# A change to a kernel

A Trainium2 kernel in raw Bass. Each change is traced through the code before it is run; then its result is given, and at the end why.

## The inputs

From the reference program:

~~~python
D_MODEL = 1024
BATCH = 1
SEQ = 1024
DEPTH = 1
CONV_WIDTH = D_MODEL // 2
RWKV_WIDTH = D_MODEL - CONV_WIDTH
RWKV_HEAD = 64
RWKV_HEADS = RWKV_WIDTH // RWKV_HEAD
CONV_K = 31
DECAY_LORA = 64
A_LORA = 64
GATE_LORA = 160
D_FF = 2816
FFN_CONV_K = 3
N_RWKV_IN = 3 * RWKV_WIDTH + DECAY_LORA + A_LORA + GATE_LORA
N_IN = 2 * CONV_WIDTH + N_RWKV_IN
RWKV_SPLITS = (RWKV_WIDTH, 2 * RWKV_WIDTH, 3 * RWKV_WIDTH,
               3 * RWKV_WIDTH + DECAY_LORA, 3 * RWKV_WIDTH + DECAY_LORA + A_LORA)
RMS_EPS = 1e-6
LN_EPS = 1e-5
LNX_EPS = 64e-5
DEPTH_2 = 2
HEAD_DIM = 64
ATTN_WIDTH = D_MODEL
N_Q_HEADS = ATTN_WIDTH // HEAD_DIM
N_KV_HEADS = N_Q_HEADS // 4
Q_PER_KV = N_Q_HEADS // N_KV_HEADS
KV_WIDTH = N_KV_HEADS * HEAD_DIM
WINDOW = 128
ATTN_BLOCK = 128
D_INNER = D_MODEL
SSM_HEAD_DIM = 64
N_SSM_HEADS = D_INNER // SSM_HEAD_DIM
N_SSM_GROUPS = 2
SSM_HEADS_PER_GROUP = N_SSM_HEADS // N_SSM_GROUPS
D_STATE = 128
CONV_WIDTH_2 = 4
CHUNK = 128
RMS_EPS_2 = 1e-5
def setup_inputs(seed=0):
    out = dict(first_inputs(seed))
    for name, value in second_inputs(seed + 1).items():
        if name != "x":
            out[name + "_2"] = value
    return out
def setup_inputs(seed=0):
    import zlib
    import numpy as np
    out = dict(_drawn_inputs(seed))
    spreads = {}
    factors = {'mix_post_g': 3.131,
     'conv_dw_b': 6.601,
     'conv_ln_g': 3.947,
     'conv_ln_b': 8.0,
     'w2': 4.409,
     'k_k': 4.347,
     'k_a': 3.777,
     'lnx_g': 5.781,
     'lnx_b': 8.0,
     'ffn_pre_g': 2.762,
     'ffn_post_g': 3.897,
     'ffn_dw_b': 6.919,
     'conv_b_2': 5.768,
     'd_skip_2': 2.752,
     'ssm_norm_w_2': 8.0,
     'sinks_2': 5.386}
    for name, (base, spread) in spreads.items():
        noise = np.random.default_rng([zlib.crc32(name.encode()), seed]).standard_normal(out[name].shape)
        drawn = base * np.exp(spread * noise) if base else spread * noise
        out[name] = __import__('jax').numpy.asarray(drawn.astype(out[name].dtype))
    for name, factor in factors.items():
        out[name] = (out[name] * factor).astype(out[name].dtype)
    return out
~~~

## The kernel

This version passes the check below. Parts that the changes do not touch are left out, as marked.

~~~python
from collections import namedtuple
from contextlib import ExitStack
import numpy as np
import concourse.bass as bass
from concourse import mybir
F32 = mybir.dt.float32
F32R = mybir.dt.float32r
ACT = mybir.ActivationFunctionType
ALU = mybir.AluOpType
AX = mybir.AxisListType.X
P = 128
T = 1024
D = 1024
TT = T // P
KT = D // P
# ... lines 16 to 20 left out
HD = 64
RH = CW // HD
LORA = 64
GLORA = 160
CH = 64
BLK = 16
D_FF = 2816
FT = D_FF // P
# ... lines 29 to 33 left out
DI = 1024
SH = DI // HD
SG = 2
# ... lines 37 to 39 left out
XT = XBC // P
# ... lines 41 to 85 left out
def alloc(m, ctx, name, shape, dtype=F32):
    m.tensors += 1
    return ctx.enter_context(m.nc.sbuf_tensor(f"{name}_sb{m.tensors}", shape, dtype))
# ... lines 89 to 94 left out
        self.ctx = ExitStack()
# ... lines 96 to 101 left out
    m.PS = m.ctx.enter_context(nc.psum_tensor("PS", [P, 8, 512], F32))
# ... lines 103 to 106 left out
    m.small = sb("small", [P, 64])
# ... lines 108 to 110 left out
    m.const = lambda name: m.consts[:, CONSTS[name][0]:CONSTS[name][0] + CONSTS[name][1]]
# ... lines 112 to 128 left out
class AdaRows:
    signals = "k_in0 k_in1 k_in2 k_in3 k_in4 k_in5 k_in6 k_in7 rows rows_out columns biased"
    def __init__(self, m, s, sub, slots, bank, row):
        self.m, self.s, self.sub, self.slots, self.bank, self.row = m, s, sub, slots, bank, row
        self.k_in = [s.k_in0, s.k_in1, s.k_in2, s.k_in3, s.k_in4, s.k_in5, s.k_in6, s.k_in7]
    def load(self, sp, k):
        at = 3 * D * self.sub
# ... lines 136 to 153 left out
    def finish(self, dve):
        m, s, i = self.m, self.s, self.sub
        dve.wait_ge(s.rows, 2)
        both = m.small[:, 32:32 + 2 * KT]
        turned = m.PS[:, self.bank, :].rearrange("p (c g a) -> p g c a", c=4, g=4)[:, :, :, 0]
# ... lines 159 to 168 left out
class NormedIn:
# ... lines 170 to 177 left out
        self.rstd, self.eps = m.small[:, TT:2 * TT], m.small[:, 2 * TT:2 * TT + 1]
        self.sums = m.small[:, 0:TT]
# ... lines 180 to 184 left out
    def sync(self, sp, first_weights=None):
# ... lines 186 to 198 left out
    def bank(self, n):
# ... lines 200 to 223 left out
    def scalar(self, act):
# ... lines 225 to 230 left out
        for k in range(TT):
# ... lines 232 to 236 left out
            nc.scalar.activation(self.rstd[:, k:k + 1], self.sums[:, k:k + 1], ACT.Sqrt, scale=1.0 / D,
                                 bias=self.eps).then_inc(s.rooted, 1)
# ... lines 239 to 241 left out
        for n in range(2 * KT):
            scale, shift = self.scale_shift(n)
# ... lines 244 to 246 left out
    def vector(self, dve):
# ... lines 248 to 257 left out
        for n in range(2 * KT):
            scale, shift = self.scale_shift(n)
# ... lines 260 to 276 left out
def half_product(m, pe, WH, WL, HH, HL, bank, half, ready=None):
# ... lines 278 to 284 left out
def in_projection(m, MIX, RKQ, V, LO, WA, G2, HH, HL, h):
    nc, t, PS = m.nc, m.t, m.PS
    with ExitStack() as ctx:
# ... lines 288 to 359 left out
        def _(act):
            h.scalar(act)
            act.wait_ge(s.om, 1)
            for n, (kind, i) in enumerate(jobs):
# ... lines 364 to 376 left out
                else:
                    r = rows((kind, i))
                    nc.scalar.activation(LO[0:r, i], bank2(m, pair(n), r), ACT.Identity,
                                         scale=om[0:r, 12 + i:13 + i]).then_inc(s.part, 1)
# ... lines 381 to 420 left out
def mixing_operands(m, MIX, RKQ, LO, WA, GM, G2, A, CS, PC, bonus, LB):
    nc, t, PS = m.nc, m.t, m.PS
    QW = 2 * P
    SLOTS = 3
    with ExitStack() as ctx:
# ... lines 426 to 442 left out
        eps = m.small[:, 0:1]
        both = m.small[:, 32:32 + 2 * KT]
# ... lines 445 to 472 left out
        def _(pe):
# ... lines 474 to 477 left out
            def spread(n, q, src, sem, count):
# ... lines 479 to 582 left out
        def _(act):
# ... lines 584 to 591 left out
            def exps(q):
# ... lines 593 to 647 left out
        def _(dve):
# ... lines 649 to 702 left out
            turned = PS[:, 5, :].rearrange("p (c g a) -> p g c a", c=4, g=4)[:, :, :, 0]
# ... lines 704 to 720 left out
def rwkv_recurrence(m, RKQ, V, A, PC, LO, G2, bonus, MIX, LB):
    nc, t, PS = m.nc, m.t, m.PS
    with ExitStack() as ctx:
# ... lines 724 to 731 left out
        S = alloc(m, ctx, "state", [P, 3, CT, HD])
        st = alloc(m, ctx, "stats", [P, 2, 4, RH])
# ... lines 734 to 779 left out
        count, filled, emptied, before, last_in, done = {"act": 0, "dve": 0}, {}, {}, {}, {}, 0
# ... lines 781 to 797 left out
        half = lambda c: slice(c * CH, (c + 1) * CH)
# ... lines 799 to 805 left out
        def _(pe):
# ... lines 807 to 814 left out
            for k, g, name, eng, banks in plan:
# ... lines 816 to 942 left out
                elif name == "YX":
                    pe.wait_ge(s.pe, filled[k, g, "S1"])
                    for f in range(CT):
                        for c in range(2):
                            last = pe.matmul(PS[half(c), b0, hcol(2 * f + 1 - c)], RKQ[feat(1 - c), f, chunk(c)],
                                             state(k, c)[feat(1 - c), f], start=False, stop=True,
                                             skip_group_check=True)
# ... lines 950 to 958 left out
        def _(act):
# ... lines 960 to 967 left out
            def turned(key, b0):
                act.wait_ge(s.pe, filled[key])
                nc.scalar.copy(MIX_Y[:, :, unit_cols(key[0])], PS[:, b0, :].rearrange("p (q c) -> p q c", q=CT)
                               ).then_inc(s.act, 1)
# ... lines 972 to 1015 left out
        def _(pool):
# ... lines 1017 to 1026 left out
            ident = m.const("ident_heads").unsqueeze(1).to_broadcast([P, RH, CH])
# ... lines 1028 to 1044 left out
        def _(dve):
# ... lines 1046 to 1069 left out
            for k, g, name, eng, banks in plan:
# ... lines 1071 to 1096 left out
                elif name == "MT":
                    ident = m.const("ident_heads").unsqueeze(1).unsqueeze(1).to_broadcast([P, 2, CT, HD])
# ... lines 1099 to 1117 left out
def out_projection(m, tiles, w, GM, X, dst):
    nc, t, PS = m.nc, m.t, m.PS
    with ExitStack() as ctx:
# ... lines 1121 to 1130 left out
        ss, rstd, eps = m.small[:, 0:TT], m.small[:, TT:2 * TT], m.small[:, 2 * TT:2 * TT + 1]
# ... lines 1132 to 1174 left out
        def _(act):
            def part(n):
# ... lines 1177 to 1179 left out
                if q >= CT and not g:
                    i = q - CT
                    nc.scalar.activation(tiles[q], tiles[q], ACT.Silu, scale=m.col("conv_ln_g", i),
                                         bias=m.col("conv_ln_b", i)).then_inc(s.gate, 1)
# ... lines 1184 to 1224 left out
def up_projection(m, MID, HH, HL, h):
    nc, t, PS = m.nc, m.t, m.PS
    with ExitStack() as ctx:
# ... lines 1228 to 1276 left out
        def _(act):
            h.scalar(act)
            with act.Fori(0, FT // 2) as i:
                for j in range(2):
                    act.wait_ge(s.mid, i * 2 + j + 1)
                    for c in range(2):
                        ch = i * 2 + (j + c * FT)
                        act.wait_ge(s.tile_done, i * 4 + 2 * j + c + 1 + 2)
                        nc.scalar.activation(Z[:, c], bank2(m, 2 * j + c), ACT.Identity,
                                             scale=col("ffn_w", i * 6 + (j + c * FT) * 3 + 2), bias=col("ffn_b", ch)
# ... lines 1287 to 1313 left out
def down_projection(m, MID, GM, src, dst, ahead):
    nc, t, PS = m.nc, m.t, m.PS
    SLOTS, LAST = 5, 4
    with ExitStack() as ctx:
# ... lines 1318 to 1328 left out
        ss, base, rstd, eps = (m.small[:, 2 * i * TT:2 * (i + 1) * TT] for i in range(4))
        eps = eps[:, 0:1]
# ... lines 1331 to 1347 left out
        def _(pool):
            for i in range(len(steps)):
# ... lines 1350 to 1354 left out
                nc.gpsimd.tensor_tensor(WL[:, i % SLOTS], RAW[:, i % 2], WH[:, i % SLOTS], ALU.subtract
                                        ).then_inc(s.split, 1)
        @block.tensor
        def _(pe):
# ... lines 1359 to 1364 left out
            for i in range(2 * FT - LAST):
                pe.wait_ge(s.split, i + 1)
                pe.wait_ge(s.low, i + 1)
                for k in range(TT):
                    if i == FT:
                        pe.wait_ge(s.moved, k + 1)
# ... lines 1371 to 1378 left out
            pe.wait_ge(s.split, 2 * FT)
# ... lines 1380 to 1385 left out
        def _(act):
            def high(i):
                if i >= SLOTS:
                    act.wait_ge(s.used, i - SLOTS + 1)
                nc.scalar.copy(MH[:, i % SLOTS], MID[:, steps[i][1]]).then_inc(s.high, 1)
            for i in range(FT):
                high(i)
            for k in range(TT):
                act.wait_ge(s.prod, k + 1)
                nc.scalar.copy(F[:, k], PS[:, k, :]).then_inc(s.moved, 1)
# ... lines 1396 to 1399 left out
            act.wait_ge(s.eps, 1)
            act.wait_ge(s.moved, TT)
            act.wait_ge(s.low, 2 * FT)
            junk = MID[:, TT, 0:NH]
            for k in range(TT):
                if k:
                    act.wait_ge(s.sq, k)
                nc.scalar.activation(junk, F[:, k], ACT.Square, accum_out=ss[:, k:k + 1]).then_inc(s.sq, 1)
            act.wait_ge(s.sq, TT)
            nc.scalar.activation(base[:, 0:TT], ss[:, 0:TT], ACT.Identity, scale=1.0 / D, bias=eps).then_inc(s.based, 1)
            act.wait_ge(s.based, 1)
            for k in range(TT):
# ... lines 1412 to 1416 left out
                nc.scalar.activation(rstd[:, k:k + 1], ss[:, TT + k:TT + k + 1], ACT.Sqrt, scale=1.0 / D,
                                     bias=base[:, k:k + 1]).then_inc(s.rooted, 1)
        @block.vector
        def _(dve):
            v = nc.vector
            v.memset(eps, RMS_EPS).then_inc(s.eps, 1)
            for i, (half, q) in enumerate(steps):
                dve.wait_ge(s.high, i + 1)
                v.tensor_tensor(ML[:, i % SLOTS], MID[:, q], MH[:, i % SLOTS], ALU.subtract).then_inc(s.low, 1)
            dve.wait_ge(s.x_in, 16)
            dve.wait_ge(s.moved, TT)
            dve.wait_ge(s.sq, TT)
            for k in range(TT):
                scaled = MID[:, TT + 1 + k % 2]
                dve.wait_ge(s.rooted, k + 1)
# ... lines 1432 to 1446 left out
class TurnedIn:
# ... lines 1448 to 1452 left out
    def tensor(self, pe, half):
        m, s = self.m, self.s
        for n in range(half * KT, half * KT + KT):
# ... lines 1456 to 1461 left out
            last.then_inc(s.turned, 1)
    def ready(self, pe, half, k):
        pe.wait_ge(self.s.low, half * KT + k + 1)
    def scalar(self, act):
        for n in range(2 * KT):
            act.wait_ge(self.s.turned, n + 1)
# ... lines 1468 to 1473 left out
class StepSizes:
# ... lines 1475 to 1480 left out
        self.sums, self.ends = m.PS[:, 0, 0:TT * SH], m.PS[:, 2, 0:TT * SH]
    def sync(self, sp):
        sp.dma_start(self.rows[:, 0], self.dt_bias.to_broadcast([P, SH])).then_inc(self.s.par_in, 16)
        sp.dma_start(self.rows[:, 1], self.a_log.to_broadcast([P, SH])).then_inc(self.s.par_in, 16)
    def scalar_raw(self, act):
# ... lines 1486 to 1491 left out
        nc.scalar.activation(self.tmp[:, 1], self.tmp[:, 0], ACT.Exp, scale=-1.0).then_inc(s.e, 1)
# ... lines 1493 to 1497 left out
    def scalar_ends(self, act):
# ... lines 1499 to 1503 left out
        act.wait_ge(s.turned, 1)
# ... lines 1505 to 1532 left out
    def tensor_sums(self, pe):
        pe.wait_ge(self.s.chain, 5 + 2 * 7 + 3)
        pe.matmul(self.sums, self.m.const("tri"), self.DA[:], start=True, stop=True).then_inc(self.s.sums, 1)
    def tensor_ends(self, pe):
        pe.wait_ge(self.s.acs, 1)
        pe.matmul(self.ends, self.m.const("minus_last"), self.NA[:], start=True, stop=True).then_inc(self.s.last, 1)
        pe.transpose(self.m.PS[:, 3, 0:TT * SH], self.NA[:], self.m.const("ident")).then_inc(self.s.turned, 1)
def projections_and_attention(m, layer, w, sinks, HH, HL, x, step, attn_d, xbc_d, gate_d, primed):
    nc, t, PS = m.nc, m.t, m.PS
    G4 = 4
    with ExitStack() as ctx:
        KH = alloc(m, ctx, "k", [P, 4, T])
        V = alloc(m, ctx, "v", [P, TT, KVW])
# ... lines 1546 to 1548 left out
        ST = alloc(m, ctx, "staged", [P, 2, T])
# ... lines 1550 to 1578 left out
        before = {job: sum(o[0] in ("xbc", "zs") for o in staged[:j] if slot[o] == slot[job])
# ... lines 1580 to 1589 left out
        def _(sp):
            step.sync(sp)
            sp.dma_start(SK[:], sinks.to_broadcast([P, QH])).then_inc(s.sink_in, 16)
            for n, (kind, i) in enumerate(jobs):
                if n >= 3:
                    sp.wait_ge(s.split, n - 2)
# ... lines 1596 to 1609 left out
        def _(pe):
            def half_tile(n, half):
                if half == 0:
                    pe.wait_ge(s.split, n + 1)
                    if n >= 2:
                        free(pe, n - 2)
                bank = 2 * pair(n) + half
# ... lines 1617 to 1640 left out
            def turn(u):
                g, nb = units[u]
                pe.wait_ge(s.probs, u + 1)
                for a in range(2):
                    if a == 0 and nb == 0:
                        pe.sem_inc(s.turned, 1)
# ... lines 1647 to 1651 left out
                    last.then_inc(s.turned, 1)
# ... lines 1653 to 1663 left out
            for n, job in enumerate(first):
# ... lines 1665 to 1668 left out
                if job[0] == "dt":
# ... lines 1670 to 1674 left out
                    last.then_inc(s.small, 1)
                if job == ("q", 0):
# ... lines 1677 to 1681 left out
                    last.then_inc(s.small, 1)
# ... lines 1683 to 1700 left out
        def _(pool):
            def split(n):
                raw = RAW[:, n % 3] if n else primed.raw
                if n:
                    pool.wait_ge(raw_in[n % 3], 16 * (n // 3 + (n % 3 > 0)))
                else:
                    pool.wait_ge(primed.ahead_in, 16)
                if n >= 2:
                    pool.wait_ge(s.tile, n - 1)
                nc.gpsimd.tensor_copy(WH[:, n % 2], raw).then_inc(s.wchain, 1)
                pool.wait_ge(s.wchain, n + 1)
                nc.gpsimd.tensor_tensor(WL[:, n % 2], raw, WH[:, n % 2], ALU.subtract).then_inc(s.split, 1)
# ... lines 1713 to 1723 left out
        def _(act):
# ... lines 1725 to 1732 left out
            def evacuate(n):
# ... lines 1734 to 1736 left out
                if kind in ("v", "dt", "xbc", "zs"):
                    st = ST[:, slot[kind, i]]
                    if before[kind, i]:
                        act.wait_ge(stage[slot[kind, i]], 16 * before[kind, i])
                    elif kind in ("dt", "xbc", "zs"):
                        act.wait_ge(s.small, 1 if kind == "dt" else 2)
# ... lines 1743 to 1754 left out
                elif kind in ("v", "dt"):
                    nc.scalar.copy(st, src).then_inc(s.act_free, 1)
                elif kind == "zs":
                    nc.scalar.activation(st, src, ACT.Silu).then_inc(s.act_free, 1)
                    act.wait_ge(s.act_free, act_jobs.index((kind, i)) + 1)
                    store((kind, i))
                else:
                    ch = layer * XT + i
                    nc.scalar.activation(st, src, ACT.Identity, bias=m.col("conv_b_2", ch),
                                         scale=m.col("conv_w_2", ch * CK2 + CK2 - 1)).then_inc(s.tap, 1)
# ... lines 1765 to 1772 left out
            def exps(u):
                g, nb = units[u]
                act.wait_ge(s.neg, u + 1)
                nc.scalar.activation(ES[:, u % 2], ES[:, u % 2], ACT.Exp).then_inc(s.exps, 1)
                for i in range(G4):
                    p = SC[:, u % 2, i, lo(nb):2 * P]
                    nc.scalar.activation(p, p, ACT.Exp, bias=NM[:, u % 2, i:i + 1],
                                         accum_out=DN[:, u % 2, i:i + 1]).then_inc(s.exps, 1)
            def move0(u):
# ... lines 1782 to 1784 left out
                act.wait_ge(s.turned, 2 * u + 1)
# ... lines 1786 to 1789 left out
            for n in range(F - 1):
                evacuate(n)
                if jobs[n] == ("dt", 0):
                    act.wait_ge(s.small, 1)
                    nc.scalar.copy(V[:], PS[:, 0:4, :].rearrange("p a b -> p (a b)").rearrange(
                        "p (l c) -> p l c", l=TT)).then_inc(s.small_free, 1)
                if jobs[n] == ("q", 0):
                    act.wait_ge(s.small, 2)
# ... lines 1798 to 1819 left out
        def _(dve):
            do = Chain(dve, s.chain)
            v = nc.vector
            def bias(u):
# ... lines 1824 to 1827 left out
                if u >= 2:
                    dve.wait_ge(s.turned, 2 * (u - 1))
# ... lines 1830 to 1839 left out
            def move1(u):
                dve.wait_ge(s.turned, 2 * u + 2)
# ... lines 1842 to 1844 left out
            def inverse(u):
                dve.wait_ge(s.exps, 5 * u + 5)
                do(v.tensor_tensor(DN[:, u % 2], DN[:, u % 2], ES[:, u % 2], ALU.add))
                v.reciprocal(RD[:, u % 2], DN[:, u % 2]).then_inc(s.rden, 1)
            def taps(n):
# ... lines 1850 to 1853 left out
                ch, st = layer * XT + i, ST[:, slot[kind, i]]
                for tap in range(1, CK2):
                    ins = v.scalar_tensor_tensor(out=st[:, tap:T], in0=bank2(m, pair(n))[:, 0:T - tap],
                                                 scalar=m.col("conv_w_2", ch * CK2 + CK2 - 1 - tap),
                                                 in1=st[:, tap:T], op0=ALU.mult, op1=ALU.add)
# ... lines 1859 to 1861 left out
            def gate(u):
# ... lines 1863 to 1873 left out
            for u in range(N + 1):
                if u < N:
                    bias(u)
# ... lines 1877 to 1880 left out
                if u:
                    taps(F + u - 1)
                    gate(u - 1)
def state_space_and_mix(m, layer, d_skip, xbc_d, gate_d, rows_d, attn_d, y_d, src, w, ln_g, ln_b, dst, ahead,
                        DT, A, NA, EI, DE, CD):
    nc, t, PS, X = m.nc, m.t, m.PS, m.HT
    GW = DI // SG
    SLOTS, WS = 3, 9
    UNITS, FREE = 4 * TT, 2 * TT + 2
    with ExitStack() as ctx:
        RS = alloc(m, ctx, "inverse_rms", [P, 2, HD])
        XB = alloc(m, ctx, "xbc", [P, 2, XT, P])
        ZS = alloc(m, ctx, "z_gate", [P, KT, P])
        YT = alloc(m, ctx, "y_turned", [P, 2, KT, P])
        E = alloc(m, ctx, "decays", [P, SLOTS, SH, P])
        XDT = alloc(m, ctx, "x_dt", [P, DI])
        XDE = alloc(m, ctx, "x_dt_decayed", [P, DI])
# ... lines 1898 to 1904 stand in the diff
        AL = alloc(m, ctx, "attn_low", [P, 2, KT, P], F32R)
        RAW = alloc(m, ctx, "w_raw", [P, 4, NH])
        WH = alloc(m, ctx, "w_high", [P, WS, NH], F32R)
        WL = alloc(m, ctx, "w_low", [P, WS, NH], F32R)
        Y, S = YS[:, 0:2], YS[:, 2:4]
        raw = YS[:].rearrange("p a (b n) -> p (a b) n", n=NH)
        LN, junk = E[:, 2].rearrange("p (a h) n -> p a (h n)", a=2), XDT[:]
        sums = m.small[:, 0:2 * TT].rearrange("p (a b) -> p a b", a=2)
# ... lines 1913 to 1919 stand in the diff
        x_in, aa_in, raw_in, y_out = [s.x_in0, s.x_in1, s.x_in2], [s.aa_in0, s.aa_in1], [s.raw0, s.raw1, s.raw2, s.raw3], [s.y_out0, s.y_out1]
        first_in = [s.first_in0, s.first_in1]
        block = ctx.enter_context(nc.Block())
# ... lines 1923 to 1932 stand in the diff
        def slot_empty(eng, i):
            j, q = (i - WS) // KT, (i - WS) % KT
            if q == KT - 1:
                eng.wait_ge(s.prod, TT * (j + 1))
            else:
                eng.wait_ge(s.piece, (KT - 1) * j + q + 1)
        heads = lambda pair: PS[:, pair, :].rearrange("p a (h c) -> p (a h) c", c=HD)
        tiles = lambda pair: PS[:, pair, :].rearrange("p a (b c) -> p (a b) c", b=4)
        chunk = lambda ap: ap.rearrange("k p t -> p k t")
        part = lambda h: slice(h % 2 * HD, (h % 2 + 1) * HD)
        turned = lambda h: PS[part(h), 2 + h // 8, h % 8 // 2 * P:(h % 8 // 2 + 1) * P]
        by_tile = lambda ap: ap.rearrange("p (k n) -> p k n", k=KT)
        @block.sync
        def _(sp):
            def rows(c):
                sp.dma_start(E[:, c % SLOTS], rows_d[c * SH:(c + 1) * SH].unsqueeze(0).to_broadcast([P, SH, P])
                             ).then_inc(row_in[c % SLOTS], 16)
            def rate_rows(c):
                if c >= 2:
                    sp.wait_ge(s.yo_out, c - 1)
                pairs = rows_d[c * SH:(c + 1) * SH].rearrange("(q a) t -> a q t", a=2)
                for a in range(2):
                    sp.dma_start(ER[part(a)], pairs[a:a + 1].to_broadcast([HD, KT, P])).then_inc(s.er_in, 16)
            def inputs(c):
                sp.dma_start(XB[:, c % 2], chunk(xbc_d[:, :, cols(c)])).then_inc(xb_in[c % 2], 16)
            def gates(c):
                if c:
                    sp.wait_ge(s.gate, c)
# ... lines 1961 to 1979 left out
            sp.dma_start(skip[:], d_skip.to_broadcast([P, SH])).then_inc(s.skip_in, 16)
# ... lines 1981 to 1992 left out
            residual(2)
            for c in range(TT):
                if c and c + 1 < TT:
                    rate_rows(c + 1)
                sp.wait_ge(s.yd, c + 1)
                if c + 3 < TT:
# ... lines 1999 to 2004 stand in the diff
                if c + 1 < TT:
                    gates(c + 1)
                for i in {0: range(KT + 4, WS + 4), 2: range(WS + 4, WS + KT + 4),
                          6: range(WS + KT + 4, WS + 2 * KT + 4)}.get(c, ()):
                    weights(i)
            store(TT - 1)
            sp.dma_start(LN[:, 0], ln_g.to_broadcast([P, D])).then_inc(s.ln_in, 16)
            sp.dma_start(LN[:, 1], ln_b.to_broadcast([P, D])).then_inc(s.ln_in, 16)
            if ahead:
                ahead.load(sp)
            for i in range(WS + 2 * KT + 4, 4 * KT):
# ... lines 2016 to 2021 left out
        def _(pe):
            pieces = [(u, q) for u in range(UNITS) for q in range(KT)]
            def fill(n):
                for _ in range(n):
                    u, q = pieces.pop(0)
                    k = u % TT
# ... lines 2028 to 2034 stand in the diff
                            pe.wait_ge(s.wfirst, i + 1)
                        else:
                            pe.wait_ge(s.wsplit, i - KT + 1)
                    for a, b in ((AH, WH), (AH, WL), (AL, WH)):
                        last = pe.matmul(PS[:, bank(u), :], a[:, u % 2, q], b[:, i % WS],
                                         start=q == 0 and a is AH and b is WH, stop=q == KT - 1 and a is AL)
# ... lines 2041 to 2044 left out
            def b_and_cb(c):
                pe.wait_ge(xb_in[c % 2], 16 * (c // 2 + 1))
                if c:
                    pe.wait_ge(s.moved, c)
                    pe.wait_ge(s.cb, c)
                for g in range(SG):
                    pe.transpose(PS[:, B_BANK, g * P:(g + 1) * P], XB[:, c % 2, KT + g], m.const("ident"))
                for g in range(SG):
                    last = pe.matmul(PS[:, B_BANK, (2 + g) * P:(3 + g) * P], XB[:, c % 2, KT + g],
                                     XB[:, c % 2, KT + SG + g], start=True, stop=True)
                last.then_inc(s.b, 1)
            def x_turned(c):
                if c:
                    pe.wait_ge(s.st_out, c)
                for q in range(KT):
                    last = pe.transpose(PS[:, q // 4, (q % 4) * P:(q % 4 + 1) * P], XB[:, c % 2, q], m.const("ident"))
                last.then_inc(s.x, 1)
            def from_state(c):
                pe.wait_ge(s.st_out, c)
                pe.wait_ge(s.y, c)
                for h in range(SH):
                    last = pe.matmul(turned(h), S[:, c % 2, h * HD:(h + 1) * HD], XB[:, c % 2, KT + SG + h // 8],
                                     start=True, stop=True)
                last.then_inc(s.yo, 1)
            def to_state(c):
                pe.wait_ge(s.moved, c + 1)
                pe.wait_ge(s.xde, c + 1)
                for g in range(SG):
                    last = pe.matmul(PS[:, g, :], BC[:, c % 2, g * P:(g + 1) * P], XDE[:, g * GW:(g + 1) * GW],
                                     start=True, stop=True)
                last.then_inc(s.st, 1)
            def within(c):
# ... lines 2077 to 2092 stand in the diff
                if c:
                    pe.wait_ge(s.normed, c)
                for q in range(KT // SG):
# ... lines 2096 to 2102 stand in the diff
            def spread(c):
                pe.wait_ge(s.inverse, c + 1)
# ... lines 2105 to 2111 stand in the diff
                        pe.wait_ge(s.spread, 2 * c + 1)
            b_and_cb(0)
            x_turned(0)
            fill(2 * KT)
            for c in range(TT):
                if c + 1 < TT:
                    b_and_cb(c + 1)
                fill(1)
                if c:
                    from_state(c)
                fill(2)
# ... lines 2123 to 2133 left out
                if c:
                    spread(c - 1)
                fill(6)
            pe.wait_ge(s.y, TT)
            pe.wait_ge(s.xde, TT)
# ... lines 2139 to 2141 left out
            spread(TT - 1)
            fill(len(pieces))
        @block.gpsimd
        def _(pool):
            def split(i):
                pool.wait_ge(raw_in[i % 4], 16 * (i // 4 - KT // 4 + 1))
                piece = RAW[:, i % 4]
                if i >= WS:
                    slot_empty(pool, i)
                nc.gpsimd.tensor_copy(WH[:, i % WS], piece).then_inc(s.wchain, 1)
                pool.wait_ge(s.wchain, i - KT + 1)
                nc.gpsimd.tensor_tensor(WL[:, i % WS], piece, WH[:, i % WS], ALU.subtract).then_inc(s.wsplit, 1)
            def grow(c):
                pool.wait_ge(s.st_out, c)
                if c >= 2:
# ... lines 2157 to 2171 stand in the diff
        def _(act):
            def load(u):
                if u < UNITS:
                    state, _, k = unit(u)
                    if state:
                        act.wait_ge(y_out[k % 2], 16 * (k // 2 + 1))
# ... lines 2178 to 2190 left out
            def norm(k):
# ... lines 2192 to 2194 left out
                nc.scalar.activation(junk, X[:, k], ACT.Square, bias=minus_mean[:, k:k + 1],
                                     accum_out=squares[:, k:k + 1]).then_inc(s.squared, 1)
                act.wait_ge(s.squared, TT + k + 1)
                nc.scalar.activation(rstd[:, k:k + 1], squares[:, k:k + 1], ACT.Sqrt, scale=1.0 / D, bias=ln_eps
                                     ).then_inc(s.root, 1)
            def move(c):
                act.wait_ge(s.b, c + 1)
                if c >= 2:
                    act.wait_ge(s.st, c - 1)
                nc.scalar.copy(BC[:, c % 2, 0:2 * P], PS[:, B_BANK, 0:2 * P]).then_inc(s.moved, 1)
            def rates(c):
                act.wait_ge(s.er_in, 32 * c)
                nc.scalar.activation(ER[:], ER[:], ACT.Exp, scale=-1.0).then_inc(s.rates, 1)
            def floors(c):
                e = E[:, c % SLOTS]
                act.wait_ge(row_in[c % SLOTS], 16 * (c // SLOTS + 1))
                for h in range(SH):
                    at = c * SH + h
                    nc.scalar.activation(e[:, h], e[:, h], ACT.Relu, bias=A[:, at:at + 1]).then_inc(s.floored, 1)
            def exps(c):
                e = E[:, c % SLOTS]
                act.wait_ge(s.floored, SH * (c + 1))
                nc.scalar.activation(e, e, ACT.Exp, scale=-1.0).then_inc(s.exps, 1)
            def square(c):
                act.wait_ge(s.gate, c + 1)
                if c:
                    act.wait_ge(s.ss, c)
                nc.scalar.activation(by_tile(Y[:, c % 2]), YT[:, c % 2], ACT.Square).then_inc(s.squared, 1)
            def root(c):
# ... lines 2224 to 2230 stand in the diff
            high(0)
            for i in range(KT):
                first(i)
            high(1)
            act.wait_ge(s.kept, 1)
            floors(0)
            high(2)
            exps(0)
# ... lines 2239 to 2241 left out
            exps(1)
            for c in range(TT):
# ... lines 2244 to 2250 left out
                else:
                    high(a + 2)
                    rates(1)
# ... lines 2254 to 2257 left out
                if c and c + 1 < TT:
                    rates(c + 1)
                if c + 2 < TT:
                    exps(c + 2)
            square(TT - 1)
            high(FREE + 1)
            root(TT - 1)
            act.wait_ge(s.kept, 4)
            act.wait_ge(s.yd, TT)
            for u in range(FREE + 2, UNITS):
# ... lines 2268 to 2273 left out
        def _(dve):
# ... lines 2275 to 2278 left out
            def add(u):
                state, half, k = unit(u)
                if u < TT and k in RESIDUAL:
                    dve.wait_ge(x_in[RESIDUAL.index(k)], 16)
                dve.wait_ge(s.prod, u + 1)
                x = X[:, k, half * NH:(half + 1) * NH]
                if state:
                    v.scalar_tensor_tensor(out=x, in0=x, scalar=1.0, in1=PS[:, bank(u), :], op0=ALU.mult, op1=ALU.add,
                                           accum_out=sums[:, half, k:k + 1]).then_inc(s.added, 1)
                else:
                    v.scalar_tensor_tensor(out=x, in0=x, scalar=ALPHA, in1=PS[:, bank(u), :], op0=ALU.mult, op1=ALU.add
                                           ).then_inc(s.added, 1)
# ... lines 2291 to 2308 left out
            def masked(c):
                dve.wait_ge(s.moved, c + 1)
                if c >= 2:
                    dve.wait_ge(s.masked, 2 * c - 2)
                v.tensor_tensor(BC[:, c % 2, 2 * P:4 * P].rearrange("p (g n) -> p g n", g=SG),
                                PS[:, B_BANK, 2 * P:4 * P].rearrange("p (g n) -> p g n", g=SG),
                                m.const("tri").unsqueeze(1).to_broadcast([P, SG, P]), ALU.mult).then_inc(s.cb, 1)
            def weigh(c):
                dve.wait_ge(s.exps, c + 1)
                dve.wait_ge(s.cb, c + 1)
                for g in range(SG):
                    e = E[:, c % SLOTS, 8 * g:8 * g + 8]
                    cb = BC[:, c % 2, (2 + g) * P:(3 + g) * P].unsqueeze(1).to_broadcast([P, SH // SG, P])
                    v.tensor_tensor(e, e, cb, ALU.mult).then_inc(s.masked, 1)
            def inputs(c):
                dve.wait_ge(s.x, c + 1)
                if c:
                    dve.wait_ge(s.yd, c)
                    dve.wait_ge(s.st, c)
                v.tensor_tensor(by_head(XDT[:]), heads(X_ST), wide(DT, c), ALU.mult).then_inc(s.xdt, 1)
                v.tensor_tensor(by_head(XDE[:]), heads(X_ST), wide(DE, c), ALU.mult).then_inc(s.xde, 1)
            def gate(c):
                dve.wait_ge(s.y, c + 1)
                dve.wait_ge(s.z_in, 16 * (c + 1))
                if c >= 2:
                    dve.wait_ge(y_out[c % 2], 16 * (c // 2))
                v.tensor_tensor(YT[:, c % 2], by_tile(Y[:, c % 2]), ZS[:], ALU.mult).then_inc(s.gate, 1)
            def invert(c):
                dve.wait_ge(s.rooted, c + 1)
                v.reciprocal(RS[:, c % 2], RS[:, c % 2]).then_inc(s.inverse, 1)
            def normalise(c):
                dve.wait_ge(s.spread, 2 * c + 2)
# ... lines 2341 to 2347 stand in the diff
            v.tensor_tensor(DE[:], DE[:], DT[:], ALU.mult).then_inc(s.kept, 1)
            v.memset(ln_eps, LN_EPS).then_inc(s.kept, 1)
            v.memset(sums, 0.0).then_inc(s.kept, 1)
            dve.wait_ge(s.kept, 2)
            masked(0)
            low(0)
            for i in range(KT):
                first(i)
            low(1)
            inputs(0)
            add(0)
# ... lines 2359 to 2367 stand in the diff
            for c in range(TT):
                y = Y[:, c % 2]
                a = 2 * c + 2
                if c:
                    add(a - 1)
                low(a + 1)
# ... lines 2374 to 2382 stand in the diff
                    if c:
                        dve.wait_ge(s.grown, c)
                        v.tensor_tensor(after, after, PS[:, X_ST, :].rearrange("p a b -> p (a b)"), ALU.add
                                        ).then_inc(s.st_out, 1)
                    else:
                        dve.wait_ge(s.wfirst, KT)
                        v.tensor_copy(after, PS[:, X_ST, :].rearrange("p a b -> p (a b)")).then_inc(s.st_out, 1)
                if c + 1 < TT:
                    masked(c + 1)
                if c and c + 1 < TT:
# ... lines 2393 to 2407 stand in the diff
                else:
                    weigh(1)
                gate(c)
            add(FREE - 1)
            low(FREE + 1)
            add(FREE)
            invert(TT - 1)
            low(FREE + 2)
            add(FREE + 1)
            normalise(TT - 1)
            for u in range(FREE + 2, UNITS):
# ... lines 2419 to 2427 left out
def first_block(m, gate, x_mid, dst, ahead):
    nc, t = m.nc, m.t
    with ExitStack() as whole:
        GM = [gate, on_the_right(m, whole, "gate", [P, D])[:]]
        with ExitStack() as mixing:
            MIX = alloc(m, mixing, "mix", [P, CT, T])
            V = alloc(m, mixing, "values", [P, CT, T])
# ... lines 2435 to 2456 left out
            tiles = [V[:, q] for q in range(CT)] + [MIX[:, q] for q in range(CT)]
            out_projection(m, tiles, t.w_out, GM[0], alloc(m, mixing, "x_tokens", [P, TT, D]), x_mid)
# ... lines 2459 to 2465 left out
def second_layer(m, i, src, dst, primed, after):
    t = m.t
    row = lambda ap: ap[i:i + 1]
    scratch = lambda name, tiles: m.nc.dram_tensor(f"{name}_{i}", (tiles, P, T), F32, kind="Internal").ap()
# ... lines 2470 to 2544 left out
~~~

## The check

Each version is built for the chip and then run in the instruction-level simulator with its race detector on. The run must end, and the outputs must be finite and agree with the reference within bounds. A version can fail by a data race, a semaphore race, a deadlock, NaN or inf, wrong values, a read of memory that it has not written, or a refusal by the build. The simulator fills memory that was never written with NaN and refuses most reads of bytes that still belong to an earlier tile.

## Change 1, to the kernel above

~~~diff
--- before.py
+++ after.py
@@ -1898,7 +1898,8 @@
         YS = alloc(m, ctx, "y_and_state", [P, 4, DI])
         ER = alloc(m, ctx, "rates", [P, KT, P])
         BC = alloc(m, ctx, "b_and_cb", [P, 2, 512])
-        SKIP = alloc(m, ctx, "skip_diagonal", [P, KT, P])
+        FS = alloc(m, ctx, "from_state", [P, KT, P])
+        skip_col = alloc(m, ctx, "skip_columns", [P, KT])
         skip = alloc(m, ctx, "skip_rows", [P, SH])
         AA = alloc(m, ctx, "attn_raw", [P, 2, KT, P])
         AH = alloc(m, ctx, "attn_high", [P, 2, KT, P], F32R)
@@ -1913,7 +1914,7 @@
         minus_mean, rstd, squares = (m.small[:, i * TT:(i + 1) * TT] for i in range(2, 5))
         eps, ln_eps = m.small[:, 40:41], m.small[:, 41:42]
         s = phase(m, "skip_in row_in0 row_in1 row_in2 xb_in0 xb_in1 z_in x_in0 x_in1 x_in2 aa_in0 aa_in1 raw0 raw1 raw2 raw3 "
-                     "b x yo st yd ss spread er_in rates kept cb moved small xdt xde yo_out st_out y gate grown floored exps masked "
+                     "b x yo st yd ss spread er_in rates kept cb moved small skipped joined xdt xde yo_out st_out y gate grown floored exps masked "
                      "squared rooted inverse normed y_out0 y_out1 high low prod added "
                      "first_in0 first_in1 wfirst whigh wchain wsplit piece ln_in centre root chain out stored")
         row_in, xb_in = [s.row_in0, s.row_in1, s.row_in2], [s.xb_in0, s.xb_in1]
@@ -1923,10 +1924,10 @@
         by_head = lambda ap: ap.rearrange("p (h c) -> p h c", h=SH)
         wide = lambda ap, c: ap[:, c * SH:(c + 1) * SH].unsqueeze(2).to_broadcast([P, SH, HD])
         cols = lambda c: slice(c * P, (c + 1) * P)
-        X_ST, YO_YD, B_BANK, OUT = slice(0, 2), slice(2, 4), 4, 5
-        bank = lambda u: OUT if u < FREE else (u - FREE) % 4
+        X_ST, YO_YD, B_BANK, NORM = slice(0, 2), slice(2, 4), 4, 6
+        bank = lambda u: 5 + 2 * (u % 2) if u < FREE else (u - FREE) % 4
         RESIDUAL = [0, 1, 4, TT]
-        before = lambda u: u if u < FREE else u - 3
+        before = lambda u: u - 1 if u < FREE else u - 3
         def unit(u):
             part, k = u // TT, u % TT
             return part // 2, part % 2, k
@@ -1999,6 +2000,7 @@
                     rows(c + 3)
                 if c + 2 < TT:
                     sp.wait_ge(s.x, c + 1)
+                    sp.wait_ge(s.skipped, c + 1)
                     inputs(c + 2)
                 if c:
                     store(c - 1)
@@ -2028,7 +2030,7 @@
                     i = u // TT * KT + q
                     if q == 0:
                         pe.wait_ge(s.low, u + 1)
-                        if u and before(u):
+                        if before(u) > 0:
                             pe.wait_ge(s.added, before(u))
                     if k == 0:
                         if i < KT:
@@ -2077,16 +2079,10 @@
                 pe.wait_ge(s.xdt, c + 1)
                 if c:
                     pe.wait_ge(s.yo_out, c)
-                else:
-                    pe.wait_ge(s.small, 2)
-                for q in range(KT):
-                    pe.matmul(PS[:, 2 + q // 4, (q % 4) * P:(q % 4 + 1) * P], SKIP[:, q], XB[:, c % 2, q],
-                              start=q % 4 == 0, stop=False, skip_group_check=True)
                 for h in range(SH):
                     if h % 8 == 0:
                         pe.wait_ge(s.masked, 2 * c + h // 8 + 1)
-                    last = pe.matmul(turned(h), XDT[:, h * HD:(h + 1) * HD], E[:, c % SLOTS, h], start=False, stop=True,
-                                     skip_group_check=True)
+                    last = pe.matmul(turned(h), XDT[:, h * HD:(h + 1) * HD], E[:, c % SLOTS, h], start=True, stop=True)
                 last.then_inc(s.yd, 1)
             def square_sums(c):
                 pe.wait_ge(s.squared, c + 1)
@@ -2096,7 +2092,7 @@
                     for r in range(4):
                         g, a = r // 2, r % 2
                         at = (g * (KT // SG) + q) * P + a * HD
-                        last = pe.matmul(PS[32 * r:32 * r + 32, 6, 0:HD], m.const("ones")[:, 0:32],
+                        last = pe.matmul(PS[32 * r:32 * r + 32, NORM, 0:HD], m.const("ones")[:, 0:32],
                                          Y[:, c % 2, at:at + HD], start=q == 0,
                                          stop=q == KT // SG - 1)
                 last.then_inc(s.ss, 1)
@@ -2105,7 +2101,7 @@
                 for a in range(2):
                     for g in range(SG):
                         r = slice(32 * (2 * g + a), 32 * (2 * g + a) + 32)
-                        last = pe.matmul(PS[:, 6 + g, a * HD:(a + 1) * HD], m.const("headpick")[r, 0:P], RS[r, c % 2],
+                        last = pe.matmul(PS[:, NORM, (1 + g) * P + a * HD:(1 + g) * P + (a + 1) * HD], m.const("headpick")[r, 0:P], RS[r, c % 2],
                                          start=True, stop=True)
                     last.then_inc(s.spread, 1)
                     if a == 0:
@@ -2157,15 +2153,26 @@
                     pool.wait_ge(s.yo, c - 1)
                 nc.gpsimd.tensor_tensor(by_head(S[:, (c + 1) % 2]), by_head(S[:, c % 2]), wide(CD, c), ALU.mult
                                         ).then_inc(s.grown, 1)
+            def skip_term(c):
+                pool.wait_ge(xb_in[c % 2], 16 * (c // 2 + 1))
+                if c >= 2:
+                    pool.wait_ge(s.ss, c - 1)
+                nc.gpsimd.tensor_tensor(by_tile(Y[:, c % 2]), XB[:, c % 2, 0:KT],
+                                        skip_col[:].unsqueeze(2).to_broadcast([P, KT, P]), ALU.mult).then_inc(s.skipped, 1)
             pool.wait_ge(s.wfirst, KT)
+            pool.wait_ge(s.small, 2)
+            skip_term(0)
             for i in range(KT, WS):
                 split(i)
-            for c in range(1, 4):
+            skip_term(1)
+            for c in range(1, TT - 1):
                 grow(c)
-            for i in range(WS, WS + KT):
-                split(i)
-            for c in range(4, TT - 1):
-                grow(c)
+                if c > 1:
+                    skip_term(c)
+                if c == 3:
+                    for i in range(WS, WS + KT):
+                        split(i)
+            skip_term(TT - 1)
             for i in range(WS + KT, 4 * KT):
                 split(i)
         @block.scalar
@@ -2224,7 +2231,7 @@
                 act.wait_ge(s.ss, c + 1)
                 if c >= 2:
                     act.wait_ge(s.spread, 2 * c - 2)
-                nc.scalar.activation(RS[:, c % 2], PS[:, 6, 0:HD], ACT.Sqrt, scale=1.0 / GW, bias=eps).then_inc(s.rooted, 1)
+                nc.scalar.activation(RS[:, c % 2], PS[:, NORM, 0:HD], ACT.Sqrt, scale=1.0 / GW, bias=eps).then_inc(s.rooted, 1)
             load(0)
             load(1)
             move(0)
@@ -2341,7 +2348,7 @@
                 for q in range(KT):
                     h = YT[:, c % 2, q]
                     ins = v.scalar_tensor_tensor(out=h, in0=h, scalar=m.col("norm_w_2", layer * KT + q),
-                                                 in1=PS[:, 6 + q // (KT // SG), 0:P], op0=ALU.mult, op1=ALU.mult)
+                                                 in1=PS[:, NORM, (1 + q // (KT // SG)) * P:(2 + q // (KT // SG)) * P], op0=ALU.mult, op1=ALU.mult)
                 ins.then_inc(s.normed, 1)
             v.memset(eps, RMS_EPS_2)
             v.tensor_scalar(A[:], NA[:], -1.0, None, ALU.mult).then_inc(s.kept, 1)
@@ -2359,9 +2366,7 @@
             dve.wait_ge(s.skip_in, 16)
             for a in range(2):
                 half = slice(a * HD, (a + 1) * HD)
-                v.tensor_tensor(SKIP[half], m.const("ident")[half].unsqueeze(1).to_broadcast([HD, KT, P]),
-                                skip[half].rearrange("p (q a) -> p a q", a=2)[:, a].unsqueeze(2).to_broadcast([HD, KT, P]),
-                                ALU.mult).then_inc(s.small, 1)
+                v.tensor_copy(skip_col[half], skip[half].rearrange("p (q a) -> p a q", a=2)[:, a]).then_inc(s.small, 1)
             low(2)
             add(1)
             weigh(0)
@@ -2374,9 +2379,7 @@
                 if c:
                     dve.wait_ge(s.yo, c)
                     dve.wait_ge(s.rates, c)
-                    if c >= 2:
-                        dve.wait_ge(s.ss, c - 1)
-                    v.tensor_tensor(by_tile(y), tiles(YO_YD), ER[:], ALU.mult).then_inc(s.yo_out, 1)
+                    v.tensor_tensor(FS[:], tiles(YO_YD), ER[:], ALU.mult).then_inc(s.yo_out, 1)
                 if c < TT - 1:
                     dve.wait_ge(s.st, c + 1)
                     after = S[:, (c + 1) % 2]
@@ -2393,15 +2396,16 @@
                     weigh(c + 1)
                 if c:
                     invert(c - 1)
-                dve.wait_ge(s.yd, c + 1)
+                dve.wait_ge(s.skipped, c + 1)
                 if c:
                     dve.wait_ge(s.yo_out, c)
-                    v.tensor_tensor(by_tile(y), by_tile(y), tiles(YO_YD), ALU.add).then_inc(s.y, 1)
-                else:
-                    v.tensor_copy(by_tile(y), tiles(YO_YD)).then_inc(s.y, 1)
+                    v.tensor_tensor(by_tile(y), by_tile(y), FS[:], ALU.add).then_inc(s.joined, 1)
+                    dve.wait_ge(s.joined, c)
+                dve.wait_ge(s.yd, c + 1)
+                v.tensor_tensor(by_tile(y), by_tile(y), tiles(YO_YD), ALU.add).then_inc(s.y, 1)
+                add(a)
                 if c + 1 < TT:
                     inputs(c + 1)
-                add(a)
                 low(a + 2)
                 if c:
                     normalise(c - 1)
~~~

### Trace

1. Hunks in order.
   - `SKIP` (4096 bytes per partition) becomes `FS` (4096) plus `skip_col` (32).
   - Semaphores `skipped` and `joined` are added.
   - `OUT` goes. `bank(u)` becomes 5 or 7 below `FREE`, `NORM` is bank 6, and `before(u)` is `u - 1`.
   - SP gains a wait on `s.skipped` ahead of `inputs(c + 2)`.
   - The `fill` guard becomes `before(u) > 0`.
   - `within` loses the skip matmuls and the wait on `s.small`; its head matmuls take `start=True`.
   - `square_sums` and `root` name `NORM` (still bank 6).
   - `spread` moves from banks 6 and 7 to columns 128..383 of bank 6.
   - Pool gains `skip_term`, called among its splits and growths.
   - `normalise` reads the new columns.
   - DVE fills `skip_col`, writes `FS`, adds in two steps, and runs `add(a)` before `inputs(c+1)`.

2. Space and names. Growth is 32 bytes per partition. `skip_col[half]` is written twice, each with `.then_inc(s.small, 1)`, after `dve.wait_ge(s.skip_in, 16)`. Pool reads it after `pool.wait_ge(s.small, 2)`. Head 2q+a lands on partition half a, column q, matching `part(h)`.

3. Output banks. Units 0, 1, 2, 17 use banks 5, 7, 5, 7; unit 18 returns to bank 0. Could unit u overwrite a bank not yet added? Unit 2 waits `added >= 1` (unit 0), and unit 17 waits `added >= 16` (units 0..15, so its bank-mate 15 is included). Units 0 and 1 have no earlier user among the units. Bank 7's old `spread` data is gone from it, so the odd units have it alone.

4. `within`. For c=0 the dropped wait on `s.small` guarded only `SKIP`, which is no longer read. For c>0, `pe.wait_ge(s.yo_out, c)` orders the writes to banks 2 and 3 behind DVE's read of `tiles(YO_YD)` into `FS`. With `start=True` each head's product is written whole; the clearing of written-bits over the bank and quadrants harms nothing, because no head accumulates afterwards.

5. `skip_term` and `Y`. `Y` overlays `raw`, and Pool first waits `s.wfirst` at KT, the same count that DVE awaits before writing the state half of the buffer. The split lines for those pieces are left out. For c=2, `Y[:, 0]` was last read by `square_sums(0)`; `pool.wait_ge(s.ss, 1)` covers it. For c=7, `ss >= 6` covers `square_sums(5)`. `gate` and `square` of the older chunk come before that through `squared`. Operands are all SBUF, so GpSimd is legal.

6. `XB` reuse. Would `inputs(c + 2)` overwrite the slot while Pool reads it? `sp.wait_ge(s.skipped, c + 1)` stands before it, and for c=0 this is the increment of `skip_term(0)`. The later `C` read in `from_state(c)` is behind the retained wait on `s.yd`.

7. DVE sums. At c=0 it waits `skipped >= 1` and `yd >= 1`, then adds `YO_YD` to the skip term. At c=1 it waits `skipped >= 2`, `yo_out >= 1`, increments `joined` to 1, waits for 1 and adds. At c=7 `joined` is 7. Each add takes one PSUM input at most. `FS` is rewritten only after the previous `joined` has been waited for.

8. Progress. Does `skip_term` ahead of the splits or growths close a cycle? `small` reaches 2 after `add(0)`, which needs unit 0, whose weights are the first KT and not Pool's. `skip_term(3)` needs `ss >= 2`, `square_sums(1)`, while the splits it delays feed unit 8, met in PE's c=3 trip. The place of `square_sums` in the PE loop is left out, but `spread(c - 1)` is printed in trip c and needs its sums, so `square_sums(1)` is due by trip 2. `add(a)` at c=0 waits `prod >= 3`; unit 2 needs `low(2)`, issued before the loop, and not `inputs(1)`. No cycle shows in the printed lines.

9. Bank 6 between engines. `square_sums(c)` waits `normed >= c`, so `normalise(c-1)` has finished reading. `spread(c)` waits `inverse >= c+1`, which follows `rooted` and hence ACT's read. `normalise` waits `spread >= 2c+2`. Across engines the bank is ordered.

10. Bank 6 within `spread`. The operands are `m.const("headpick")[r, 0:P]` and `RS[r, c % 2]` with `r = slice(32*(2g+a), ...)`: 32 rows each, output `[P, 64]`, all four quadrants.
    - At c=0, a=0: g=0 uses rows 0..31, g=1 uses rows 64..95.
    - At a=1 they use rows 32..63 and 96..127.
    
    The row groups therefore differ between the two matmuls of one pass. Formerly g=0 wrote bank 6 and g=1 bank 7. Both now write bank 6, columns 128..191 and 256..319, on the same partitions.

11. Does any wait part that pair? `last.then_inc(s.spread, 1)` comes after the g loop, and `pe.wait_ge(s.spread, 2 * c + 1)` stands under `if a == 0`, after both. That wait parts the a passes only, each of which used to give every row group its own bank. Nothing lies between g=0 and g=1. Disjoint columns do not help: the Trainium skill's PSUM page says that different row tiles may not access one bank at the same time, that software must synchronise them, and that TensorE writes from different row tiles of one tiling mode into one bank and quadrant raise `PSUM_COLLISION`.

12. Could TensorE's queue order close it? The skill's TensorE page has matmuls start and complete in program order, but matmuls on distinct row groups run concurrently, starting about 4 ns apart. Each streams 64 columns, so the writes overlap. By contrast `square_sums` takes all 128 rows and separate column quadrants, so its matmuls share one row tile.

13. Weighing. Steps 2 to 9 close on printed lines. The pair in step 10 writes one bank and quadrant from two row groups with no wait, on every chunk, first in `spread(0)`. The data would otherwise be right, so the expected failure is a PSUM bank conflict reported as a data race.

Verdict before the run: it fails with a data race (chance of passing: 10 in 100).

### Result

The version failed with a data race.

~~~text
PsumBankConflict: PSUM bank conflict (core 0): PE WRITE(PS) and the earlier PE WRITE(PS) both use PSUM bank 6, partitions 0-31, and nothing orders them: the earlier instruction is PE instruction #11286 and engine PE is only synchronized with PE instructions through #11246. PSUM collision: two Tensor Engine matmuls from different row tiles (stationary operands at SBUF partitions 0 and 64, tiling mode 32x128) write the same PSUM bank quadrant (partitions 0-127 and 0-127) without ordering. The PE array runs different row tiles of one tiling mode concurrently; on trn2 this is NRT error 1004 (PSUM_COLLISION) at 4 or more fp32 columns per matmul and silently wrong sums at 1-2 columns.
Prior Instruction I-15457 :  PE Matmult wait:S[inverse_12]>=1 out=[dt.float32@PS_set+3200:[[4096, 128], [1, 64]]] in=[dt.float32@inverse_rms_sb90_set:[[128, 32], [1, 64]], dt.float32@consts_sb2_set+2240:[[2752, 32], [1, 128]]] start_tensor_calc=True stop_tensor_calc=True tile_size=(32, 128) tile_position=(0, 0) 
Current Instruction I-15458 :  PE Matmult out=[dt.float32@PS_set+3328:[[4096, 128], [1, 64]]] in=[dt.float32@inverse_rms_sb90_set+8192:[[128, 32], [1, 64]], dt.float32@consts_sb2_set+178368:[[2752, 32], [1, 128]]] start_tensor_calc=True stop_tensor_calc=True tile_size=(32, 128) tile_position=(64, 0)  update:S[spread_12]++1
~~~

## Trying a fix

Steps 10 and 11 found it: I-15457 and I-15458 are g=0 and g=1 of the first pass in `spread(0)`, row tiles 0 and 64, both in bank 6. Bank 6 has room but no other bank is free, so a counted wait must part each neighbouring pair.

~~~diff
--- before.py
+++ after.py
@@ -2104,7 +2104,7 @@
                         last = pe.matmul(PS[:, NORM, (1 + g) * P + a * HD:(1 + g) * P + (a + 1) * HD], m.const("headpick")[r, 0:P], RS[r, c % 2],
                                          start=True, stop=True)
-                    last.then_inc(s.spread, 1)
-                    if a == 0:
-                        pe.wait_ge(s.spread, 2 * c + 1)
+                        last.then_inc(s.spread, 1)
+                        if a + g < 2:
+                            pe.wait_ge(s.spread, 4 * c + 2 * a + g + 1)
             b_and_cb(0)
             x_turned(0)
@@ -2231,5 +2231,5 @@
                 act.wait_ge(s.ss, c + 1)
                 if c >= 2:
-                    act.wait_ge(s.spread, 2 * c - 2)
+                    act.wait_ge(s.spread, 4 * c - 4)
                 nc.scalar.activation(RS[:, c % 2], PS[:, NORM, 0:HD], ACT.Sqrt, scale=1.0 / GW, bias=eps).then_inc(s.rooted, 1)
             load(0)
@@ -2345,5 +2345,5 @@
                 v.reciprocal(RS[:, c % 2], RS[:, c % 2]).then_inc(s.inverse, 1)
             def normalise(c):
-                dve.wait_ge(s.spread, 2 * c + 2)
+                dve.wait_ge(s.spread, 4 * c + 4)
                 for q in range(KT):
                     h = YT[:, c % 2, q]
~~~

Each of the four matmuls now raises `s.spread`, and the next waits for counts 4c+1, 4c+2 and 4c+3, so no two row tiles meet in bank 6. `root` needs `spread(c - 2)` whole, 4c-4; `normalise` needs 4c+4. No semaphore or space is added. The remaining risks are a left-out wait on `s.spread` that keeps the old count, and a second fault in the new skip path that the early stop hid. Both look small. Chance of passing: 86 in 100.

The patched version passed the check.

The run confirms that the ordered matmuls and the counts 4c-4 and 4c+4 agree, and that no left-out wait on `s.spread`, a risk guessed at, breaks the check; the patched version was not run on a chip. The patch cures the fault. It gives up the overlap of g=0 and g=1 in each pass. "must part" is too strong: operands spanning all 128 rows, as in `square_sums`, would share one row tile.

## Why change 1 failed

The deciding rule is on the Trainium skill's PSUM page and in the message: different row tiles of one tiling mode may not write one bank and quadrant at once, and TensorE queue order does not prevent it. Before the change `6 + g` protected these lines: the two row tiles of one pass wrote different banks. A chip would be harmed: the PSUM page gives error 1004 at four or more fp32 columns, and these matmuls write 64.

The trace in hindsight. No deciding step needs changing: steps 10 and 11 hold and settled the verdict. Step 12 rightly refused program order as a cure and cleared `square_sums`, whose operands span all 128 rows.

Step 8 rested partly on left-out lines (the place of `square_sums` in the PE loop), and step 5 on unseen split lines. The patched version keeps `skip_term`, the new Pool order, `FS`, and banks 5 and 7, so its pass settles those doubts for the simulator.

To carry over. When matmuls of one tiling mode whose stationary operands start at different 32-row groups are moved into one PSUM bank, check that a wait or an explicit drain separates each pair that shares a quadrant; disjoint columns and TensorE queue order do not suffice.
